# A change to a kernel

A Trainium2 kernel in Tile for eight cores. Each change is traced through the code before it is run; then its result is given, and at the end why.

## The inputs

From the reference program:

~~~python
D_MODEL = 1024
BATCH = 1
SEQ = 512
DEPTH = 1
N_HEADS = 8
HEAD_DIM = 64
ATT_WIDTH = N_HEADS * HEAD_DIM
LRU_WIDTH = 1024
LRU_BLOCKS = 8
LRU_BLOCK_DIM = LRU_WIDTH // LRU_BLOCKS
LRU_C = 8.0
CONV_WIDTH = 4
IN_PROJ = 3 * ATT_WIDTH + 2 * LRU_WIDTH
PL_DIM = 256
N_EXPERTS = 32
TOP_K = 4
D_EXPERT = 1024
SWIGLU_LIMIT = 7.0
SWIGLU_ALPHA = 1.702
Q_BLOCK = 128
MOE_BLOCK = 128
EPS = 1e-6
kernel_name = "hybrid_stickbreak_rglru_moe_block"
~~~

The reference program's inputs, by name, type and shape, before any split over the cores:

~~~text
x: bfloat16 [1, 512, 1024]
p: bfloat16 [1, 1, 512, 256]
norm_mix_g: bfloat16 [1, 1024]
w_in: bfloat16 [1, 1024, 3584]
conv_w: bfloat16 [1, 4, 1024]
conv_b: bfloat16 [1, 1024]
lru_wa: bfloat16 [1, 8, 128, 128]
lru_ba: bfloat16 [1, 1024]
lru_wx: bfloat16 [1, 8, 128, 128]
lru_bx: bfloat16 [1, 1024]
lru_lambda: bfloat16 [1, 1024]
w_att_out: bfloat16 [1, 512, 1024]
w_lru_out: bfloat16 [1, 1024, 1024]
w_merge: bfloat16 [1, 1024, 2048]
b_merge: bfloat16 [1, 2048]
w_out: bfloat16 [1, 1024, 1024]
norm_moe_g: bfloat16 [1, 1024]
w_router: bfloat16 [1, 1024, 32]
b_router: bfloat16 [1, 32]
w_gate_up: bfloat16 [1, 32, 1024, 2048]
b_gate_up: bfloat16 [1, 32, 2048]
w_down: bfloat16 [1, 32, 1024, 1024]
b_down: bfloat16 [1, 32, 1024]
norm_pl_g: bfloat16 [1, 1024]
w_pl_gate: bfloat16 [1, 1024, 1024]
b_pl_gate: bfloat16 [1, 1024]
w_pl_proj: bfloat16 [1, 256, 1024]
norm_pl_post_g: bfloat16 [1, 1024]
norm_final_g: bfloat16 [1024]
~~~

## The kernel

This version passes the check below.

~~~python
import contextlib
import concourse.bass as bass
import concourse.tile as tile
from concourse import mybir
ALL = ("core_a", "core_b", "hbm")
F16 = mybir.dt.float16
F32 = mybir.dt.float32
I32 = mybir.dt.int32
BF = mybir.dt.bfloat16
ACT = mybir.ActivationFunctionType
ALU = mybir.AluOpType
ENG = mybir.EngineType
P = 128
S = 512
D = 1024
CAP = 128
EPS = 1e-6
GROUPS = [list(range(8))]
NW = 11
def input_shard_spec():
    return {
        "conv_w": (None, None, ALL),
        "conv_b": (None, ALL),
        "lru_wa": (None, ALL, None, None),
        "lru_ba": (None, ALL),
        "lru_wx": (None, ALL, None, None),
        "lru_bx": (None, ALL),
        "lru_lambda": (None, ALL),
        "w_out": (None, ALL, None),
        "w_gate_up": (None, ALL, None, None),
        "b_gate_up": (None, ALL, None),
        "w_down": (None, ALL, None, None),
        "b_down": (None, ALL, None),
        "p": (None, None, ALL, None),
    }
def kernel(tc: tile.TileContext, ins: dict, outs: list) -> None:
    nc = tc.nc
    pid = nc.partition_id()
    ins = {k: h[tuple(slice(None) for _ in h.shape)] for k, h in ins.items()}
    outs = [h[tuple(slice(None) for _ in h.shape)] for h in outs]
    v, a, g, t = nc.vector, nc.scalar, nc.gpsimd, nc.tensor
    def all_gather(out_ap, in_ap, pattern, sizes=None):
        with tc.collective(replica_groups=GROUPS, shared_outs=[out_ap], sems=1) as cc:
            (recv,) = cc.sems
            inc = cc.remote_dma_broadcast_einops(out_ap, in_ap, remote_sem=recv, repeat=pattern, sizes=sizes)
            cc.wait_inc(recv, inc, acquire=[out_ap])
    def token_reduce_scatter(out, src, produce, parts):
        w = 4 // parts
        for i in range(parts):
            produce(range(w * i, w * i + w))
            o, x = out[16 * w * i:16 * w * (i + 1), :], src[:, w * i:w * i + w, :]
            with tc.collective(replica_groups=GROUPS, shared_outs=[o], shared_ins=[x], sems=1) as cc:
                inc = cc.remote_dma_broadcast_einops(o, x, remote_sem=cc.sems[0], reduce="R (S p) n f -> S (n p) f", op=ALU.add, sizes={"n": w})
                cc.wait_inc(cc.sems[0], inc, acquire=[o], acquire_for_writing=[x])
    with contextlib.ExitStack() as stack:
        const = stack.enter_context(tc.sbuf_pool(name="const", bufs=1))
        wexp = stack.enter_context(tc.sbuf_pool(name="wexp", bufs=1))
        ps = stack.enter_context(tc.psum_pool(name="ps", bufs=1))
        late = stack.enter_context(tc.sbuf_pool(name="late", bufs=1))
        pre_cm = tc.sbuf_pool(name="pre", bufs=1)
        pre = pre_cm.__enter__()
        def bank(dt=F32):
            return ps.tile([P, 2048 // mybir.dt.size(dt)], dt, tag="bank", bufs=8, name="bank")
        def warm(rhs, lhsT, n):
            o = bank()
            for _ in range(n):
                t.matmul(o[0:lhsT.shape[1], :], lhsT, rhs, start=True, stop=True)
        def after(*prior):
            st = contextlib.ExitStack()
            for p in prior:
                st.enter_context(tc.issue_after(p.ins))
            return st
        def act_tables(name, *prior):
            with after(*prior):
                return a.preload_act_table_set(name)
        chunks = [0]
        def chunk(shape=(P, 8, 512), dt=BF, name="w"):
            if name == "w":
                chunks[0] += 1
            if name.startswith("x") or NW < chunks[0] <= NW + 3:
                w = wexp.tile(list(shape), dt, tag="w3", bufs=3, name=name)
                return w
            return wexp.tile(list(shape), dt, tag="w", bufs=NW, name=name)
        xt = chunk((P, 4, D), BF, "xt")
        xr = ins["x"][0].rearrange("(n p) f -> p n f", p=P)
        for n in range(4):
            nc.sync.dma_start(out=xt[:, n, :], in_=xr[:, n, :])
        xs = chunk((P, 4, D), F16, "xs")
        xT = chunk((P, 8, S), F16, "xT")
        vr1 = pre.tile([18, P], BF, name="vr1")
        vr2 = pre.tile([112, P], BF, name="vr2")
        nc.sync.dma_start(out=vr1[0:8, :], in_=ins["norm_mix_g"][0].rearrange("(r c) -> r c", c=P))
        nc.scalar.dma_start(out=vr1[8:12, :], in_=ins["conv_w"][0])
        nc.scalar.dma_start(out=vr1[12:13, :], in_=ins["conv_b"])
        nc.scalar.dma_start(out=vr1[13:14, :], in_=ins["lru_ba"])
        bm = ins["b_merge"].rearrange("o (t r c) -> (o t) r c", t=2, c=P)
        nc.gpsimd.dma_start(out=vr1[14:15, :], in_=ins["lru_bx"])
        nc.gpsimd.dma_start(out=vr1[15:16, :], in_=ins["lru_lambda"])
        nc.gpsimd.dma_start(out=vr1[16:18, :], in_=bm[:, bass.ds(pid, 1), :].rearrange("t r c -> t (r c)"))
        ident = const.tile([P, P], F16, name="ident")
        identb = const.tile([P, P], BF, name="identb")
        ones = const.tile([P, P], F16, name="ones")
        negones = const.tile([P, P], F16, name="negones")
        negtri = const.tile([P, P], F16, name="negtri")
        trist = const.tile([P, P], F16, name="trist")
        iota1 = const.tile([P, CAP], F16, name="iota1")
        iota_f = const.tile([P, CAP], F32, name="iota_f")
        kc = const.tile([P, 4], F32, name="kc")
        g.memset(ones[:], 1.0)
        g.memset(kc[:, 0:1], -0.5)
        g.memset(kc[:, 1:2], 1e-18)
        g.affine_select(out=ident[:], in_=ones[:], compare_op=ALU.is_equal, fill=0.0, base=0, pattern=[[-1, P]], channel_multiplier=1)
        v.tensor_copy(identb[:], ident[:])
        mhalf = kc[:, 0:1]
        zt = const.tile([P, 512], F16, name="zt")
        v.memset(zt[:], 0.0)
        warm(zt[:], zt[:, 0:P], 15)
        win = ins["w_in"][0].rearrange("(k p) c -> p k c", p=P)
        wmg = ins["w_merge"][0].rearrange("(k p) c -> p k c", p=P)
        Wu = pre.tile([P, 8, P], BF, name="Wu")
        Wqk = pre.tile([P, 8, P], BF, name="Wqk")
        Wv = pre.tile([P, 8, 64], BF, name="Wv")
        Wg = pre.tile([P, 8, P], BF, name="Wg")
        Wma = pre.tile([P, 8, P], BF, name="Wma")
        Wml = pre.tile([P, 8, P], BF, name="Wml")
        Wa = pre.tile([P, P], BF, name="Wa")
        Wx = pre.tile([P, P], BF, name="Wx")
        Wao = pre.tile([P, 4, P], BF, name="Wao")
        Wlo = pre.tile([P, 8, P], BF, name="Wlo")
        Wo = pre.tile([P, D], BF, name="Wo")
        nc.sync.dma_start(out=Wu[:], in_=win[:, :, bass.ds(pid * 128 + 1536, 128)])
        nc.sync.dma_start(out=Wqk[:, :, 0:64], in_=win[:, :, bass.ds(pid * 64, 64)])
        nc.sync.dma_start(out=Wqk[:, :, 64:128], in_=win[:, :, bass.ds(pid * 64 + 512, 64)])
        nc.sync.dma_start(out=Wa[:], in_=ins["lru_wa"][0, 0])
        nc.sync.dma_start(out=Wx[:], in_=ins["lru_wx"][0, 0])
        nc.sync.dma_start(out=Wg[:], in_=win[:, :, bass.ds(pid * 128 + 2560, 128)])
        nc.sync.dma_start(out=Wv[:], in_=win[:, :, bass.ds(pid * 64 + 1024, 64)])
        nc.sync.dma_start(out=Wma[:], in_=wmg[:, :, bass.ds(pid * 128, 128)])
        nc.sync.dma_start(out=Wml[:], in_=wmg[:, :, bass.ds(pid * 128 + 1024, 128)])
        V = late.tile([P, 130], F32, name="V")
        vps = bank(BF)
        t.transpose(vps[:, 0:18], vr1[:], identb[0:18, 0:18])
        v.tensor_copy(V[:, 0:18], vps[:, 0:18])
        HB = late.tile([P, 4], F32, name="HB")
        v.tensor_scalar(HB[:, 0:2], V[:, 13:15], 0.5, None, ALU.mult)
        v.tensor_scalar(HB[:, 2:4], V[:, 16:18], 0.5, None, ALU.mult)
        ssq = pre.tile([P, 4], F32, name="ssq")
        rst = pre.tile([P, 4], F32, name="rst")
        tps = [bank(F16) for _ in range(4)]
        for n in range(4):
            if n % 2:
                a.activation(xs[:, n, :], xt[:, n, :], ACT.Square, accum_out=ssq[:, n:n + 1])
            else:
                v.scalar_tensor_tensor(xs[:, n, :], xt[:, n, :], 1.0, xt[:, n, :], ALU.mult, ALU.mult, accum_out=ssq[:, n:n + 1])
            v.tensor_scalar(rst[:, n:n + 1], ssq[:, n:n + 1], 1.0 / D, EPS, ALU.mult, ALU.add)
            lastpow = g.tensor_tensor(rst[:, n:n + 1], rst[:, n:n + 1], mhalf, ALU.pow)
            v.tensor_scalar(xs[:, n, :], xt[:, n, :], rst[:, n:n + 1], None, ALU.mult)
            for k in range(8):
                t.transpose(tps[k // 2][:, (k % 2) * 512 + n * P:(k % 2) * 512 + (n + 1) * P], xs[:, n, k * P:(k + 1) * P], ident[:])
        c2 = late.tile([P, 2], F32, name="c2")
        a.activation(c2[:, 1:2], V[:, 15:16], ACT.Softplus, scale=-1.0)
        v.tensor_scalar(c2[:, 0:1], c2[:, 1:2], 4.0, None, ALU.mult)
        v.tensor_scalar(c2[:, 1:2], c2[:, 1:2], -4.0, None, ALU.mult)
        for k in range(8):
            src = tps[k // 2][:, (k % 2) * 512:(k % 2) * 512 + 512]
            if k % 2:
                a.activation(xT[:, k, :], src, ACT.Copy, scale=V[:, k:k + 1])
            else:
                v.tensor_scalar(xT[:, k, :], src, V[:, k:k + 1], None, ALU.mult)
        wao = ins["w_att_out"][0].rearrange("(R m p) c -> R p m c", R=8, p=16)
        wlo = ins["w_lru_out"][0].rearrange("(R m p) c -> R p m c", R=8, p=16)
        xown = late.tile([64, D], BF, name="xown")
        wr = late.tile([P, 8, 32], BF, name="wr")
        brt = late.tile([64, 32], BF, name="brt")
        bpg = late.tile([1, D], BF, name="bpg")
        pt = late.tile([64, 256], BF, name="pt")
        gfin = late.tile([64, D], BF, name="gfin")
        plg = late.tile([64, D], F16, name="plg")
        fs = late.tile([64, 12], F32, name="fs")
        with tc.issue_after(lastpow.ins):
            for m in range(8):
                nc.gpsimd.dma_start(out=Wlo[:, m, :], in_=wlo[:, :, m, bass.ds(pid * 128, 128)])
            for m in range(4):
                nc.gpsimd.dma_start(out=Wao[:, m, :], in_=wao[:, :, m, bass.ds(pid * 128, 128)])
        g.memset(negones[:], -1.0)
        g.affine_select(out=negtri[:], in_=negones[:], compare_op=ALU.is_ge, fill=0.0, base=0, pattern=[[-1, P]], channel_multiplier=1)
        g.affine_select(out=trist[:], in_=ones[:], compare_op=ALU.is_gt, fill=0.0, base=0, pattern=[[1, P]], channel_multiplier=-1)
        g.iota(iota_f[:], pattern=[[1, CAP]], base=1, channel_multiplier=0, allow_small_or_imprecise_dtypes=True)
        g.tensor_copy(iota1[:], iota_f[:])
        nc.sync.dma_start(out=Wo[:], in_=ins["w_out"][0])
        gt = late.tile([P, 8, CAP], F16, name="gt")
        ut = late.tile([P, 8, CAP], F16, name="ut")
        yTs = [late.tile([P, 8, CAP], F16, name=f"yT{i}") for i in range(2)]
        for w in (gt, ut, *yTs):
            g.memset(w[:], 0.0)
        own = pre.tile([64, 3 * S], F16, name="own")
        gat = late.tile([P, 4, 3 * S], F16, name="gat", tag="gat")
        e2r = late.tile([64, D], F16, name="e2r")
        pay = late.tile([64, 1056], F16, name="pay")
        X = late.tile([P, 4, 3 * S], F16, name="X", tag="gat")
        Wgu = {}
        Wdn = {}
        held = {}
        def load_half(h):
            n, u = h // 2, h % 2
            e, part = n // 6, n % 6
            if u == 0:
                held[n] = chunk()
            w = held[n]
            k = slice(4 * u, 4 * u + 4)
            if 9 <= h < 32:
                dep = own[0:1, 2 * S - 1:3 * S:S] if h < 15 else (e2[0:1, 3, 511:1023:511] if h < 20 else pay[0:1, 1054:1056])
                g.tensor_copy(w[0:1, 0, u * 256:u * 256 + 2] if part < 4 else w[0:1, 4 * u, 0:2], dep)
            if part < 4:
                src = ins["w_gate_up"][0, e].rearrange("(k p) (u c) -> p k u c", p=P, u=2)[:, :, u, part * 256:(part + 1) * 256]
                nc.sync.dma_start(out=w[:, :, u * 256:(u + 1) * 256], in_=src)
                Wgu[e, part] = w
            else:
                hf = part - 4
                src = ins["w_down"][0, e].rearrange("(k p) c -> p k c", p=P)[:, k, hf * 512:(hf + 1) * 512]
                nc.sync.dma_start(out=w[:, k, :], in_=src)
                Wdn[e, hf] = w
        for h in range(6):
            load_half(h)
        nc.sync.dma_start(out=vr2[0:8, :], in_=ins["norm_moe_g"][0].rearrange("(r c) -> r c", c=P))
        nc.sync.dma_start(out=vr2[8:16, :], in_=ins["norm_pl_g"][0].rearrange("(r c) -> r c", c=P))
        nc.sync.dma_start(out=vr2[80:112, :], in_=ins["b_down"][0].rearrange("e (j c) -> (e j) c", c=P))
        nc.sync.dma_start(out=vr2[16:80, :], in_=ins["b_gate_up"][0].rearrange("e (j c) -> (e j) c", c=P))
        nc.sync.dma_start(out=xown[:], in_=ins["x"][0, bass.ds(pid * 64, 64), :])
        nc.sync.dma_start(out=wr[:], in_=ins["w_router"][0].rearrange("(k p) e -> p k e", p=P))
        nc.sync.dma_start(out=brt[:], in_=ins["b_router"].to_broadcast([64, 32]))
        nc.sync.dma_start(out=bpg[:], in_=ins["b_pl_gate"])
        nc.sync.dma_start(out=pt[:], in_=ins["p"][0, 0])
        nc.sync.dma_start(out=gfin[:], in_=ins["norm_final_g"].unsqueeze(0).to_broadcast([64, D]))
        for h in range(6, 9):
            load_half(h)
        def load_rest(lo, hi):
            for h in range(lo, hi):
                load_half(h)
        def proj(W):
            o = bank()
            for k in range(8):
                t.matmul(o[:], W[:, k, :], xT[:, k, :], start=(k == 0), stop=(k == 7))
            return o
        pu = proj(Wu)
        uc = pre.tile([P, S], F32, name="uc", tag="uca2")
        uch = pre.tile([P, S], F16, name="uch")
        v.tensor_scalar(uc[:], pu[:], V[:, 11:12], V[:, 12:13], ALU.mult, ALU.add)
        for j in range(2):
            sft = 3 - j
            v.scalar_tensor_tensor(uc[:, sft:S], pu[:, 0:S - sft], V[:, 8 + j:9 + j], uc[:, sft:S], ALU.mult, ALU.add)
        v.scalar_tensor_tensor(uch[:, 1:S], pu[:, 0:S - 1], V[:, 10:11], uc[:, 1:S], ALU.mult, ALU.add)
        v.tensor_copy(uch[:, 0:1], uc[:, 0:1])
        pqk = proj(Wqk)
        qT = pre.tile([64, S], F16, name="qT")
        kT = pre.tile([64, S], F16, name="kT")
        a.activation(qT[:], pqk[0:64, :], ACT.Copy, scale=0.125)
        a.copy(kT[:], pqk[64:128, :])
        sps = []
        for b in range(4):
            w = S - b * P
            pz = bank()
            t.matmul(pz[:, 0:w], kT[:, b * P:(b + 1) * P], qT[:, b * P:S], start=True, stop=True)
            sp = pre.tile([P, w], F16, name=f"sp{b}")
            last_sp = a.activation(sp[:], pz[:, 0:w], ACT.Softplus)
            v.tensor_tensor(sp[:, 0:P], sp[:, 0:P], trist[:], ALU.mult)
            sps.append(sp)
        prr = bank()
        t.matmul(prr[:], Wa[:], uch[:], start=True, stop=True)
        pii = bank()
        t.matmul(pii[:], Wx[:], uch[:], start=True, stop=True)
        pg = proj(Wg)
        tr = pre.tile([P, S], F32, name="tr")
        ti = pre.tile([P, S], F16, name="ti")
        tT = pre.tile([P, S], F32, name="tT")
        gl = pre.tile([P, S], F16, name="gl")
        at = pre.tile([P, S], F32, name="at")
        a2 = pre.tile([P, S], F32, name="a2", tag="uca2")
        hs = tr
        pre1 = act_tables("gelu_apprx_tanh_and_others", last_sp)
        with after(pre1):
            th = [a.activation(tr[:], prr[:], ACT.Tanh, bias=HB[:, 0:1], scale=0.5),
                  a.activation(tT[:], tr[:], ACT.Tanh, bias=c2[:, 0:1], scale=c2[:, 0:1]),
                  a.activation(ti[:], pii[:], ACT.Tanh, bias=HB[:, 1:2], scale=0.5),
                  a.activation(gl[:], pg[:], ACT.Gelu_apprx_tanh)]
        pre2 = act_tables("natural_log_exp_and_others", *th)
        with after(pre2):
            a.activation(at[:], tr[:], ACT.Exp, bias=c2[:, 1:2], scale=c2[:, 1:2])
        bt = pre.tile([P, S], F16, name="bt")
        rt_ = tT
        v.scalar_tensor_tensor(bt[:], ti[:], 1.0, uch[:], ALU.add, ALU.mult)
        v.tensor_tensor(a2[:], at[:], at[:], ALU.mult)
        v.scalar_tensor_tensor(a2[:], a2[:], 1.0, tT[:], ALU.add, ALU.mult)
        with after(pre2):
            a.activation(rt_[:], a2[:], ACT.Ln, bias=kc[:, 1:2])
            lexp = [a.activation(rt_[:], rt_[:], ACT.Exp, scale=-0.5)]
        v.tensor_tensor(a2[:], a2[:], rt_[:], ALU.mult)
        v.tensor_tensor(hs[:], a2[:], rt_[:], ALU.mult)
        v.tensor_tensor(a2[:], a2[:], bt[:], ALU.mult)
        v.scalar_tensor_tensor(a2[:], hs[:], 3.0, a2[:], ALU.subtract, ALU.mult)
        v.tensor_tensor_scan(hs[:], at[:], a2[:], 0.0, ALU.mult, ALU.add)
        for hf in range(2):
            v.tensor_tensor(own[:, hf * S:(hf + 1) * S], hs[hf * 64:(hf + 1) * 64, :], gl[hf * 64:(hf + 1) * 64, :], ALU.mult)
        pv = bank()
        for n in range(4):
            for k in range(8):
                t.matmul(pv[:, n * 64:(n + 1) * 64], xT[:, k, n * P:(n + 1) * P], Wv[:, k, :], start=(k == 0), stop=(k == 7))
        vv = pre.tile([P, 4, 64], F16, name="vv")
        v.tensor_copy(vv[:].rearrange("p a b -> p (a b)"), pv[:, 0:256])
        pat = bank()
        for b in range(4):
            w = S - b * P
            pw = bank()
            t.matmul(pw[:, 0:w], kT[:, b * P:(b + 1) * P], qT[:, b * P:S], start=True, stop=False)
            for c in range(b, 4):
                t.matmul(pw[:, (c - b) * P:w], (negtri if c == b else negones)[:], sps[c][:], start=False, stop=(c == 3))
            ww = pre.tile([P, S], F16, name="ww", tag="ww", bufs=2)
            with after(pre2):
                lexp.append(a.activation(ww[:, 0:w], pw[:, 0:w], ACT.Exp))
            v.tensor_tensor(ww[:, 0:P], ww[:, 0:P], trist[:], ALU.mult)
            t.matmul(pat[0:64, b * P:S], vv[:, b, :], ww[:, 0:w], start=(b == 0), stop=(b == 3))
        v.tensor_copy(own[:, 2 * S:3 * S], pat[0:64, :])
        pma = proj(Wma)
        pml = proj(Wml)
        ta = pre.tile([P, S], F16, name="ta")
        tl = pre.tile([P, S], F16, name="tl")
        pre3 = act_tables("exp_and_others", *lexp)
        with after(pre3):
            a.activation(ta[:], pma[:], ACT.Tanh, bias=HB[:, 2:3], scale=0.5)
            a.activation(tl[:], pml[:], ACT.Tanh, bias=HB[:, 3:4], scale=0.5)
        all_gather(gat[:], own[:], "R (n p) f -> S (R p) n f", sizes={"n": 4})
        load_rest(9, 15)
        warm(sps[0][:], trist[:], 16)
        v.tensor_scalar(tl[:], tl[:], -0.25, -0.25, ALU.mult, ALU.add)
        py = bank()
        for n in range(4):
            t.matmul(py[:], Wao[:, n, :], gat[:, n, 2 * S:3 * S], start=(n == 0), stop=(n == 3))
        m1 = uch
        m2 = bt
        mg = pre.tile([P, 4, 8, 16], F16, name="mg")
        v.scalar_tensor_tensor(m1[:], ta[:], 1.0, py[:], ALU.add, ALU.mult)
        py2 = bank()
        for hf in range(2):
            for n in range(4):
                t.matmul(py2[:], Wlo[:, hf * 4 + n, :], gat[:, n, hf * S:(hf + 1) * S], start=(hf + n == 0), stop=(hf + n == 4))
        v.tensor_tensor(m2[:], tl[:], py2[:], ALU.mult)
        v.tensor_tensor(mg[:], m1[:].rearrange("p (s n q) -> p n s q", s=8, n=4), m2[:].rearrange("p (s n q) -> p n s q", s=8, n=4), ALU.add)
        e2 = late.tile([P, 4, 3 * S], F16, name="e2", tag="gat")
        def out_proj(tiles):
            for n in tiles:
                for hf in range(2):
                    o = bank()
                    t.matmul(o[:], mg[:, n].rearrange("p s q -> p (s q)"), Wo[:, hf * 512:(hf + 1) * 512], start=True, stop=True)
                    if hf:
                        v.tensor_scalar(e2[:, n, hf * 512:(hf + 1) * 512], o[:], 0.5, None, ALU.mult)
                    else:
                        a.activation(e2[:, n, hf * 512:(hf + 1) * 512], o[:], ACT.Copy, scale=0.5)
        token_reduce_scatter(e2r, e2[:, :, 0:D], out_proj, 1)
        load_rest(15, 20)
        vps2 = bank(BF)
        t.transpose(vps2[:, 0:112], vr2[:], identb[0:112, 0:112])
        v.tensor_copy(V[:, 18:130], vps2[:, 0:112])
        wrg = late.tile([P, 8, 32], F16, name="wrg")
        v.tensor_tensor(wrg[:], wr[:], V[:, 18:26].unsqueeze(2).to_broadcast([P, 8, 32]), ALU.mult)
        h1 = late.tile([64, D], F32, name="h1")
        sc = late.tile([64, 8], F32, name="sc")
        jk = late.tile([64, D], F16, name="jk")
        for hf in range(2):
            c = slice(hf * 512, hf * 512 + 512)
            v.tensor_tensor(h1[:, c], xown[:, c], e2r[:, c], ALU.add)
            a.activation(jk[:, c], h1[:, c], ACT.Square, scale=1.0 / 32, accum_out=sc[:, hf:hf + 1])
        v.tensor_scalar(sc[:, 2:3], sc[:, 0:1], sc[:, 1:2], EPS, ALU.add, ALU.add)
        g.tensor_tensor(sc[:, 3:4], sc[:, 2:3], mhalf[0:64], ALU.pow)
        a.activation(pay[:, 0:512], h1[:, 0:512], ACT.Copy, scale=sc[:, 3:4])
        v.tensor_scalar(pay[:, 512:1024], h1[:, 512:1024], sc[:, 3:4], None, ALU.mult)
        x2T = late.tile([P, 8, 64], F16, name="x2T")
        tpx = bank(F16)
        for k in range(8):
            t.transpose(tpx[:, k * 64:(k + 1) * 64], pay[:, k * P:(k + 1) * P], ident[0:64, 0:64])
        v.tensor_copy(x2T[:].rearrange("p k q -> p (k q)"), tpx[:, 0:512])
        pl = bank()
        for k in range(8):
            t.matmul(pl[0:64, 0:32], x2T[:, k, :], wrg[:, k, :], start=(k == 0), stop=(k == 7))
        lg = late.tile([64, 32], F32, name="lg")
        m8 = late.tile([64, 8], F32, name="m8")
        ex = late.tile([64, 32], F32, name="ex")
        v.tensor_tensor(lg[:], pl[0:64, 0:32], brt[:], ALU.add)
        v.max(m8[:], lg[:])
        v.tensor_scalar(sc[:, 4:5], m8[:, 0:1], -1.0, None, ALU.mult)
        exps = a.activation(ex[:], lg[:], ACT.Exp, bias=sc[:, 4:5], scale=1.0)
        act_tables("sigmoid_and_others", exps)
        v.tensor_scalar(lg[:], lg[:], m8[:, 3:4], None, ALU.is_ge)
        v.scalar_tensor_tensor(ex[:], ex[:], 1.0, lg[:], ALU.mult, ALU.mult, accum_out=sc[:, 5:6])
        v.reciprocal(sc[:, 5:6], sc[:, 5:6])
        v.tensor_scalar(pay[:, 1024:1056], ex[:], sc[:, 5:6], None, ALU.mult)
        pre_cm.__exit__(None, None, None)
        mo = stack.enter_context(tc.sbuf_pool(name="moe", bufs=1))
        all_gather(X[:, :, 0:1056], pay[:], "R (n p) f -> S (R p) n f", sizes={"n": 4})
        load_rest(20, 48)
        warm(x2T[:].rearrange("p k q -> p (k q)"), trist[:], 13)
        Wpp = chunk()
        gpost = Wpp[0:64, 4:6, :].rearrange("p h c -> p (h c)")
        nc.sync.dma_start(out=Wpp[:, 0:4, :].rearrange("p (k h) c -> p k (h c)", h=2), in_=ins["w_pl_proj"][0].rearrange("(k p) c -> p k c", p=P))
        nc.sync.dma_start(out=gpost, in_=ins["norm_pl_post_g"].to_broadcast([64, D]))
        Wpg = []
        for hf in range(2):
            w = chunk()
            nc.sync.dma_start(out=w[:], in_=ins["w_pl_gate"][0].rearrange("(k p) c -> p k c", p=P)[:, :, hf * 512:(hf + 1) * 512])
            Wpg.append(w)
        G = mo.tile([P, 4, 4], F32, name="G")
        M = mo.tile([P, 4, 4], F16, name="M")
        v.tensor_copy(G[:], X[:, :, 1024:1056][:, :, bass.ds(pid * 4, 4)])
        v.tensor_scalar(M[:], G[:], 0.0, None, ALU.is_gt)
        pc = bank()
        for n in range(4):
            t.matmul(pc[:, 0:4], ones[:], M[:, n, :], start=(n == 0), stop=(n == 3))
        pp = bank()
        t.matmul(pp[:, 0:16], trist[:], M[:].rearrange("p n e -> p (n e)"), start=True, stop=False, skip_group_check=True)
        for n in range(3):
            for n2 in range(n + 1, 4):
                t.matmul(pp[:, n2 * 4:n2 * 4 + 4], ones[:], M[:, n, :], start=False, stop=(n == 2), skip_group_check=True)
        cnt = mo.tile([P, 4], I32, name="cnt")
        v.tensor_scalar(cnt[:], pc[:, 0:4], 16.0, float(CAP), ALU.max, ALU.min)
        pos1 = mo.tile([P, 4, 4], F32, name="pos1")
        v.scalar_tensor_tensor(pos1[:].rearrange("p n e -> p (n e)"), pp[:, 0:16], 1.0, M[:].rearrange("p n e -> p (n e)"), ALU.add, ALU.mult)
        Sel = mo.tile([P, 4, 4, CAP], BF, name="Sel")
        posh = mo.tile([P, 4, 4], F16, name="posh")
        v.tensor_copy(posh[:], pos1[:])
        SGT = mo.tile([P, 4, 4, P], F16, name="SGT")
        for e in range(4):
            v.tensor_tensor(Sel[:, :, e, :], iota1[:].unsqueeze(1).to_broadcast([P, 4, CAP]), posh[:, :, e:e + 1].to_broadcast([P, 4, CAP]), ALU.is_equal)
        rt, rv, ra = [], [], []
        def widths(e):
            val = nc.values_load(cnt[0:1, e:e + 1], engines=[ENG.PE, ENG.Activation, ENG.DVE], min_val=16, max_val=CAP,
                                 skip_runtime_bounds_check_because="clamped to [16, CAP] by the instruction that wrote it")
            for eng, lst in ((t, rt), (v, rv), (a, ra)):
                r = eng.shape_register(e)
                eng.move_shape([r], [[(1, val)]])
                lst.append(r)
        def gather(e):
            widths(e)
            xe = mo.tile([P, 8, CAP], BF, name="xe", tag="xe", bufs=4)
            for k4 in range(2):
                o = bank()
                for kk in range(4):
                    k = k4 * 4 + kk
                    for n in range(4):
                        t.matmul(o[:, kk * CAP:(kk + 1) * CAP].shape_from_register(rt[e]), X[:, n, k * P:(k + 1) * P],
                                 Sel[:, n, e, :].shape_from_register(rt[e]), start=(n == 0), stop=(n == 3))
                for kk in range(4):
                    k = k4 * 4 + kk
                    src = o[:, kk * CAP:(kk + 1) * CAP]
                    if kk % 2:
                        a.activation(xe[:, k, :].shape_from_register(ra[e]), src.shape_from_register(ra[e]), ACT.Copy, scale=V[:, 18 + k:19 + k])
                    else:
                        v.tensor_scalar(xe[:, k, :].shape_from_register(rv[e]), src.shape_from_register(rv[e]), V[:, 18 + k:19 + k], None, ALU.mult)
            return xe
        def scatter_weights(e):
            SG = mo.tile([P, 4, CAP], F16, name="SG", tag="SG", bufs=2)
            for n in range(4):
                v.tensor_scalar(SG[:, n, :], iota1[:], pos1[:, n, e:e + 1], G[:, n, e:e + 1], ALU.is_equal, ALU.mult)
            o = bank(F16)
            for n in range(4):
                t.transpose(o[:, n * P:(n + 1) * P], SG[:, n, :], ident[:])
            a.copy(SGT[:, e].rearrange("p n q -> p (n q)"), o[:, 0:512])
        def gate_up(e, xe):
            actT = mo.tile([P, 8, CAP], BF, name="actT", tag="actT", bufs=2)
            sg = mo.tile([P, 8, CAP], F16, name="sg", tag="sg", bufs=2)
            for j2 in range(4):
                W = Wgu[e, j2]
                o = bank()
                for q in range(4):
                    for k in range(8):
                        t.matmul(o[:, q * CAP:(q + 1) * CAP].shape_from_register(rt[e]), W[:, k, q * P:(q + 1) * P],
                                 xe[:, k, :].shape_from_register(rt[e]), start=(k == 0), stop=(k == 7))
                for q in range(2):
                    j = j2 * 2 + q
                    c = 34 + e * 16 + j
                    v.tensor_scalar(gt[:, j, :].shape_from_register(rv[e]), o[:, q * CAP:(q + 1) * CAP].shape_from_register(rv[e]),
                                    V[:, c:c + 1], 7.0, ALU.add, ALU.min)
                    a.activation(ut[:, j, :].shape_from_register(ra[e]), o[:, (q + 2) * CAP:(q + 3) * CAP].shape_from_register(ra[e]),
                                 ACT.Identity, bias=V[:, c + 8:c + 9])
                sl = slice(j2 * 2, j2 * 2 + 2)
                a.activation(sg[:, sl], gt[:, sl], ACT.Sigmoid, scale=1.702)
                v.tensor_scalar(ut[:, sl], ut[:, sl], 7.0, -7.0, ALU.min, ALU.max)
                v.tensor_tensor(sg[:, sl], sg[:, sl], gt[:, sl], ALU.mult)
                v.scalar_tensor_tensor(actT[:, sl], ut[:, sl], 1.0, sg[:, sl], ALU.add, ALU.mult)
            return actT
        ys = {}
        def down(e, actT):
            yT = yTs[e % 2]
            y = mo.tile([P, D], F16, name="y", tag="y", bufs=4)
            for hf in range(2):
                o = bank()
                for q in range(4):
                    for k in range(8):
                        t.matmul(o[:, q * CAP:(q + 1) * CAP].shape_from_register(rt[e]), Wdn[e, hf][:, k, q * P:(q + 1) * P],
                                 actT[:, k, :].shape_from_register(rt[e]), start=(k == 0), stop=(k == 7))
                for q in range(4):
                    d = hf * 4 + q
                    c = 98 + e * 8 + d
                    src = o[:, q * CAP:(q + 1) * CAP]
                    if q % 2:
                        a.activation(yT[:, d, :].shape_from_register(ra[e]), src.shape_from_register(ra[e]), ACT.Identity, bias=V[:, c:c + 1])
                    else:
                        v.tensor_scalar(yT[:, d, :].shape_from_register(rv[e]), src.shape_from_register(rv[e]), V[:, c:c + 1], None, ALU.add)
            o = bank(F16)
            for d in range(8):
                t.transpose(o[:, d * P:(d + 1) * P], yT[:, d, :], ident[:])
            for hf in range(2):
                (v.tensor_copy if hf else a.copy)(y[:, hf * 512:(hf + 1) * 512], o[:, hf * 512:(hf + 1) * 512])
            ys[e] = y
        e4r = e2r
        e4 = mo.tile([P, 4, D], F16, name="e4")
        xes = [gather(0), gather(1)]
        acts = [gate_up(0, xes[0])]
        scatter_weights(0)
        xes.append(gather(2))
        acts.append(gate_up(1, xes[1]))
        down(0, acts[0])
        scatter_weights(1)
        xes.append(gather(3))
        acts.append(gate_up(2, xes[2]))
        down(1, acts[1])
        scatter_weights(2)
        scatter_weights(3)
        down(2, acts[2])
        acts.append(gate_up(3, xes[3]))
        for n in range(4):
            for hf in range(2):
                o = bank()
                for i in range(3):
                    t.matmul(o[:], SGT[:, i, n, :], ys[i][:, hf * 512:(hf + 1) * 512], start=(i == 0), stop=(i == 2))
                (v.tensor_copy if hf else a.copy)(e4[:, n, hf * 512:(hf + 1) * 512], o[:])
        down(3, acts[3])
        def combine(tiles):
            for n in tiles:
                for hf in range(2):
                    o = bank()
                    dst = e4[:, n, hf * 512:(hf + 1) * 512]
                    if not hf:
                        t.matmul(o[:], ident[:], dst, start=True, stop=False)
                    t.matmul(o[:], SGT[:, 3, n, :], ys[3][:, hf * 512:(hf + 1) * 512], start=(hf == 1), stop=True)
                    if hf:
                        v.tensor_tensor(dst, o[:], dst, ALU.add)
                    else:
                        a.copy(dst, o[:])
        gs = mo.tile([64, D], F16, name="gs")
        token_reduce_scatter(e4r, e4[:, :, 0:D], combine, 2)
        ptT = mo.tile([P, 2, 64], BF, name="ptT")
        tb = bank(BF)
        for k in range(2):
            t.transpose(tb[:, k * 64:(k + 1) * 64], pt[:, k * P:(k + 1) * P], identb[0:64, 0:64])
        v.tensor_copy(ptT[:].rearrange("p k q -> p (k q)"), tb[:, 0:128])
        plv = X[0:64, 0, 0:D]
        for hf in range(2):
            o = bank()
            c = slice(hf * 512, hf * 512 + 512)
            for k in range(2):
                t.matmul(o[0:64, :], ptT[:, k, :], Wpp[:, 2 * k + hf, :], start=(k == 0), stop=(k == 1))
            v.tensor_copy(plv[:, c], o[0:64, :])
            a.activation(gs[:, c], o[0:64, :], ACT.Square, scale=1.0 / 32, accum_out=fs[:, hf:hf + 1])
        def rstd(i):
            v.tensor_scalar(fs[:, i + 2:i + 3], fs[:, i:i + 1], fs[:, i + 1:i + 2], EPS, ALU.add, ALU.add)
            g.tensor_tensor(fs[:, i + 3:i + 4], fs[:, i + 2:i + 3], mhalf[0:64], ALU.pow)
            return fs[:, i + 3:i + 4]
        r = rstd(0)
        v.scalar_tensor_tensor(plg[:], plv, r, gpost, ALU.mult, ALU.mult)
        warm(x2T[:].rearrange("p k q -> p (k q)"), trist[:], 40)
        hn = pay
        hg = mo.tile([64, D], F32, name="hg")
        jf = jk
        ob = pay[:, 0:1024].bitcast(BF)
        hnT = mo.tile([P, 8, 64], F16, name="hnT")
        for hf in range(2):
            c = slice(hf * 512, hf * 512 + 512)
            v.tensor_tensor(h1[:, c], h1[:, c], e4r[:, c], ALU.add)
            a.activation(jf[:, c], h1[:, c], ACT.Square, scale=1.0 / 32, accum_out=fs[:, 4 + hf:5 + hf])
        r = rstd(4)
        a.activation(hn[:, 0:512], h1[:, 0:512], ACT.Copy, scale=r)
        v.tensor_scalar(hn[:, 512:1024], h1[:, 512:1024], r, None, ALU.mult)
        tb2 = bank(F16)
        for k in range(8):
            t.transpose(tb2[:, k * 64:(k + 1) * 64], hn[:, k * P:(k + 1) * P], ident[0:64, 0:64])
        v.tensor_tensor(hnT[:], tb2[:, 0:512].rearrange("p (k q) -> p k q", k=8), V[:, 26:34].unsqueeze(2).to_broadcast([P, 8, 64]), ALU.mult)
        for hf in range(2):
            c = slice(hf * 512, hf * 512 + 512)
            o = bank()
            t.matmul(o[0:64, :], ones[0:1, 0:64], bpg[0:1, c], start=True, stop=False)
            for k in range(8):
                t.matmul(o[0:64, :], hnT[:, k, :], Wpg[hf][:, k, :], start=False, stop=(k == 7))
            a.activation(gs[:, c], o[0:64, :], ACT.Sigmoid)
            v.tensor_tensor(gs[:, c], gs[:, c], plg[:, c], ALU.mult)
            v.tensor_tensor(h1[:, c], h1[:, c], gs[:, c], ALU.add)
            a.activation(jf[:, c], h1[:, c], ACT.Square, scale=1.0 / 32, accum_out=fs[:, 8 + hf:9 + hf])
        for hf in range(2):
            c = slice(hf * 512, hf * 512 + 512)
            v.tensor_tensor(hg[:, c], h1[:, c], gfin[:, c], ALU.mult)
        r = rstd(8)
        a.activation(ob[:, 0:512], hg[:, 0:512], ACT.Copy, scale=r)
        v.tensor_scalar(ob[:, 512:1024], hg[:, 512:1024], r, None, ALU.mult)
        oall = chunk((P, 4, D), BF, "oall")
        all_gather(oall[:], ob, "R (n p) f -> S (R p) n f", sizes={"n": 4})
        osrc = outs[0][0].rearrange("(R n p) f -> R p n f", R=8, n=4)
        for n in range(4):
            (nc.scalar if n % 2 else nc.sync).dma_start(out=osrc[:, :, n, :], in_=oall[:, n, :])
~~~

## The check

Each version is built for the chip and then run in the instruction-level simulator with its race detector on. The run must end, and the outputs must be finite and agree with the reference within bounds. A version can fail by a data race, a semaphore race, a deadlock, NaN or inf, wrong values, a read of memory that it has not written, or a refusal by the build. The simulator fills memory that was never written with NaN and refuses most reads of bytes that still belong to an earlier tile. Tile gives a tile its slot at its first write; tiles of one tag take their slots in the order in which the code first writes them, while other ready work may be reordered; a deadlock over slots is found when the kernel is built.

## Change 1, to the kernel above

~~~diff
--- before.py
+++ after.py
@@ -421,6 +421,10 @@
                 t.matmul(pp[:, n2 * 4:n2 * 4 + 4], ones[:], M[:, n, :], start=False, stop=(n == 2), skip_group_check=True)
         cnt = mo.tile([P, 4], I32, name="cnt")
         v.tensor_scalar(cnt[:], pc[:, 0:4], 16.0, float(CAP), ALU.max, ALU.min)
+        cmax = mo.tile([P, 1], F32, name="cmax")
+        v.tensor_reduce(cmax[:], pc[:, 0:4], mybir.AxisListType.X, ALU.max)
+        cmi = mo.tile([P, 1], I32, name="cmi")
+        v.tensor_copy(cmi[:], cmax[:])
         pos1 = mo.tile([P, 4, 4], F32, name="pos1")
         v.scalar_tensor_tensor(pos1[:].rearrange("p n e -> p (n e)"), pp[:, 0:16], 1.0, M[:].rearrange("p n e -> p (n e)"), ALU.add, ALU.mult)
         Sel = mo.tile([P, 4, 4, CAP], BF, name="Sel")
@@ -533,6 +537,53 @@
                     t.matmul(o[:], SGT[:, i, n, :], ys[i][:, hf * 512:(hf + 1) * 512], start=(i == 0), stop=(i == 2))
                 (v.tensor_copy if hf else a.copy)(e4[:, n, hf * 512:(hf + 1) * 512], o[:])
         down(3, acts[3])
+        def overflow():
+            Gp = mo.tile([P, 4, 4], F32, name="Gp")
+            v.tensor_scalar(Gp[:], pos1[:], float(CAP), None, ALU.is_gt)
+            v.tensor_tensor(Gp[:], Gp[:], G[:], ALU.mult)
+            xf = chunk((P, 8, S), BF, "w_xf")
+            for k in range(8):
+                o = bank(F16)
+                for n in range(4):
+                    t.transpose(o[:, n * P:(n + 1) * P], X[:, n, k * P:(k + 1) * P], ident[:])
+                v.tensor_scalar(xf[:, k, :], o[:, 0:S], V[:, 18 + k:19 + k], None, ALU.mult)
+            af = chunk((P, 8, S), BF, "w_af")
+            sf = chunk((P, 4, S), F16, "w_sf")
+            for e in range(4):
+                for part in range(4):
+                    W = chunk((P, 8, 512), BF, "w_f")
+                    for u in range(2):
+                        src = ins["w_gate_up"][0, e].rearrange("(k p) (u c) -> p k u c", p=P, u=2)[:, :, u, part * 256:(part + 1) * 256]
+                        nc.sync.dma_start(out=W[:, :, u * 256:(u + 1) * 256], in_=src)
+                    for q in range(2):
+                        j = part * 2 + q
+                        c = 34 + e * 16 + j
+                        og, ou = bank(), bank()
+                        for k in range(8):
+                            t.matmul(og[:], W[:, k, q * P:(q + 1) * P], xf[:, k, :], start=(k == 0), stop=(k == 7))
+                        for k in range(8):
+                            t.matmul(ou[:], W[:, k, (q + 2) * P:(q + 3) * P], xf[:, k, :], start=(k == 0), stop=(k == 7))
+                        v.tensor_scalar(sf[:, 0, :], og[:], V[:, c:c + 1], 7.0, ALU.add, ALU.min)
+                        a.activation(sf[:, 2, :], sf[:, 0, :], ACT.Sigmoid, scale=1.702)
+                        v.tensor_scalar(sf[:, 1, :], ou[:], V[:, c + 8:c + 9], 7.0, ALU.add, ALU.min)
+                        v.tensor_scalar(sf[:, 1, :], sf[:, 1, :], -7.0, None, ALU.max)
+                        v.tensor_tensor(sf[:, 2, :], sf[:, 2, :], sf[:, 0, :], ALU.mult)
+                        v.scalar_tensor_tensor(af[:, j, :], sf[:, 1, :], 1.0, sf[:, 2, :], ALU.add, ALU.mult)
+                brow = chunk((1, D), BF, "w_b")
+                nc.sync.dma_start(out=brow[:], in_=ins["b_down"][0, e:e + 1, :])
+                for hf in range(2):
+                    W = chunk((P, 8, 512), BF, "w_f")
+                    nc.sync.dma_start(out=W[:], in_=ins["w_down"][0, e].rearrange("(k p) c -> p k c", p=P)[:, :, hf * 512:(hf + 1) * 512])
+                    for n in range(4):
+                        o = bank()
+                        t.matmul(o[:], ones[0:1, 0:P], brow[0:1, hf * 512:(hf + 1) * 512], start=True, stop=False)
+                        for k in range(8):
+                            t.matmul(o[:], af[:, k, n * P:(n + 1) * P], W[:, k, :], start=False, stop=(k == 7))
+                        dst = e4[:, n, hf * 512:(hf + 1) * 512]
+                        v.scalar_tensor_tensor(dst, o[:], Gp[:, n, e:e + 1], dst, ALU.mult, ALU.add)
+        over = nc.values_load(cmi[0:1, 0:1], min_val=0, max_val=S, skip_runtime_bounds_check_because="a count of at most S tokens")
+        with tc.If(over > CAP):
+            overflow()
         def combine(tiles):
             for n in tiles:
                 for hf in range(2):
~~~

### Trace

1. Hunks in order.
 - Hunk 1 adds `cmax` [P,1] F32 and `cmi` [P,1] I32 in pool `mo`. It reads `pc[:, 0:4]` in PSUM with a reduce, then casts.
 - Hunk 2 adds `overflow()`: `Gp` in `mo`; chunks `w_xf`, `w_af`, `w_sf`, `w_f`, `w_b`; banks of tag `bank`; reads of `X`, `V`, `G`, `pos1`; a read-modify-write of `e4`.
 - It then adds a `values_load` of `cmi[0:1, 0:1]` and `tc.If(over > CAP)`, placed between `down(3, acts[3])` and `combine`.

2. Hunk 1: are the bytes written, and are the operands legal? `pc[:, 0:4]` is written by four matmuls of `ones` against `M[:, n, :]`, n = 0 to 3, one accumulation group closed by `stop=(n == 3)`. Each partition therefore holds the four expert counts. The reduce runs on the Vector engine along the free axis from one PSUM input, with an F32 output in SBUF, so no narrow accumulation arises. `v.tensor_copy(cmi[:], cmax[:])` casts integers of at most 512, which are exact. The positional order (out, in, axis, op) of `tensor_reduce` appears nowhere else in the printed code, so that signature rests on the builder.

3. Space is tight, so it is added in bytes per partition, with tiles rounded to 32.
 - `const`: seven 256 B tiles, plus 512, 32 and 1024, gives 3360.
 - `wexp`: 14 slots of 8192 gives 114688.
 - `late`: 42592, with the shared `gat` tag at 12288.
 - `mo` before the change: 50656, led by `xe` 8192, `y` 8192, `e4` 8192, and 4096 each for `Sel`, `SGT`, `actT`, `sg`, `hg`.
 - The sum is 211296. The new tiles add 32 + 32 + 64, giving 211424.
 The Trainium skill's SBUF page leaves about 208 KiB usable, 212992 B. About 1.5 KiB remains. `pre` is closed before `mo` opens and is smaller, at about 43 KB.

4. Which tag do the new chunks take? The test is `name.startswith("x") or NW < chunks[0] <= NW + 3`. All new names start with "w_", and only `name == "w"` increments the counter. The counter stands at 24 expert chunks plus `Wpp` and two `Wpg`, so 27, and 11 < 27 <= 14 is false. All go to tag `w`, 11 slots of 8192 B. The largest new tile is (P,8,512) BF, 8192 B; `w_sf` is 4096 B and `w_b` 2048 B. No slot grows.

5. Can tag `w` run out and deadlock? `Wpp`, `Wpg[0]` and `Wpg[1]` are first written before the branch and last read after it, so 3 slots stay taken. The 21 expert tiles of this tag have their last readers in `gate_up` and `down`, all before the branch in code order. That leaves 8 slots.
 - First trip: `xf` takes one, then W for e=0 part 0, then `sf`, then `af`. Seven are now held counting the three outside, and 4 remain beside the current W.
 - Middle trip, e=1: four `w_f`, one `brow`, two `w_f`. Each W's last matmul precedes the next W's need; `brow` lives through both `hf` loops. At most `xf`, `af`, `sf`, `brow` and one W must be live, 5 of 8.
 - Last trip, e=3, hf=1: `af`, `brow` and the current W, 3 of 8.
 `oall` comes after `xf`, `af` and `sf` are dead. A strict ring would meet `Wpp`'s live slot at the ninth new tile, but slots are allocated from a free pool, so no wait on a later reader follows.

6. PSUM: does the branch need more than 8 banks? `og, ou = bank(), bank()` takes no slot until the first matmul into each. `og` is filled by eight matmuls, `ou` by eight more, and both are drained by the Vector engine. Two live banks suffice. Earlier banks, such as the F16 transpose bank of `down(3)`, are read by copies that do not depend on the branch. Each group has its own tile and hence its own bank, so no `first_mm` clears a neighbour's bits.

7. Does the value reach every engine that branches? The earlier load names `engines=[ENG.PE, ENG.Activation, ENG.DVE]`; this one names none. The branch body uses Tensor, Vector, Scalar and Sync. What the default covers is not printed; an unnamed list reads as all engines. `cmi` is written long before by `v.tensor_copy`, and Tile orders that read. The bounds 0 to S=512 hold the true maximum of 512.

8. Contents if the branch runs. Transposes `X[:, n, k*P:(k+1)*P]` F16 with `ident` F16 into `bank(F16)`: 4 × 128 elements make 512 columns, matching `xf[:, k, :]`. `X` columns 0:1024 were written by the gather and are overwritten (`plv`) only after the branch. For q=0, part=3: j=6, c=34+16e+6; gate columns `q*P` and up columns `(q+2)*P` match the `u*256` layout. Clamping of the up half is add, min 7, then max -7, and of the gate half add, min 7, both equal to `gate_up`. `sf[:, 3, :]` is never written and never read.

9. Down half: `ones[0:1, 0:P]` F16 against `brow` BF, one partition, opens the group; eight matmuls add to it in F32. The final op reads PSUM `o` and SBUF `dst`, so only one PSUM tensor input, with `Gp[:, n, e:e+1]` F32 as a pointer scalar. `e4[:, n, ...]` was fully written by the i<3 loop for n 0 to 3 and both halves. `b_down` is sharded on experts, so local rows e = 0 to 3 exist.

10. Are tokens counted twice? `Sel` matches positions 1 to 128 against `iota1`. `Gp` keeps `pos1 > 128`. The sets are disjoint, and expert 3's first 128 positions still come from `combine`. With the branch taken the result is complete.

11. Branch not taken: is anything after it dependent on a tile written only inside? `combine` reads `e4`, `SGT` and `ys`, all written outside. 512 tokens × 4 / 32 gives 64 per expert on average, and the passing version drops positions over 128 yet agrees, so the skip path is likely. `Gp`, `xf`, `af` and `sf` have no reader outside.

12. Ordering around the `If`. `token_reduce_scatter` shares `e4[:, w*i:w*i+w, :]` only after `produce`, hence after the branch. Cores may branch differently, but no collective or remote semaphore sits inside it. Tile generates the semaphores across the conditional, so a skipped body leaves no hand-written wait. The only activation inside is Sigmoid, and the `sigmoid_and_others` preload follows the softmax exp.

13. Weighing: no certain fault appears. The riskiest new access is the body's use of tag `w` while `Wpp` and `Wpg` are live, closed by 5 required tiles in 8 free slots. Behind it stand the unprinted `tensor_reduce` signature and slot release inside a conditional (a build-time deadlock or refusal). The forecast is a pass, with deadlock as the next candidate.

Verdict before the run: it passes the check (chance of passing: 70 in 100).

### Result

The version deadlocked.

~~~text
concourse.bass_interp.DeadlockException: Deadlock detected!
Tile w_xf_2095 (needed by I-2091, BassTileConditionalBlock from kernel.py::585) is waiting for a slot of tag 'w' of pool 'wexp' (bufs=11); only 3 of that tag's slots are held (by w_723, w_726, w_728), but this control-flow block can't start until as many are free as its body uses.
If the tiles on a line above must be live at the same time, raise bufs= for their tag or give some of them another tag.
Core 0, ins I-3340, InstMatmult from kernel.py::593 deadlocked waiting for instruction I-3258, InstTensorScalarPtr from kernel.py::583 to complete in instruction I-3340
Core 0, ins I-3340, InstMatmult from kernel.py::593 deadlocked waiting for instruction I-3328, InstMatmult from kernel.py::579 to start in instruction I-3340
Core 0, ins I-3341, InstMatmult from kernel.py::594 deadlocked waiting for instruction I-3328, InstMatmult from kernel.py::579 to start in instruction I-3341
Core 0, ins I-3341, InstMatmult from kernel.py::594 deadlocked waiting for instruction I-3340, InstMatmult from kernel.py::593 to start in instruction I-3341
Core 0, ins I-3342, InstTensorCopy from kernel.py::598 deadlocked waiting for instruction I-3341, InstMatmult from kernel.py::594 to complete in instruction I-3342
Core 0, ins I-3342, InstTensorCopy from kernel.py::598 deadlocked waiting for instruction I-3258, InstTensorScalarPtr from kernel.py::583 to complete in instruction I-3342
Core 0, ins I-3342, InstTensorCopy from kernel.py::598 deadlocked waiting for instruction I-3340, InstMatmult from kernel.py::593 to complete in instruction I-3342
Core 0, ins I-3342, InstTensorCopy from kernel.py::598 deadlocked waiting for instruction I-3328, InstMatmult from kernel.py::579 to start in instruction I-3342
Core 0, ins I-3344, InstMatmult from kernel.py::594 deadlocked waiting for instruction I-3340, InstMatmult from kernel.py::593 to start in instruction I-3344
[cut]
~~~

## Trying a fix

The message says that the conditional block cannot start until as many slots of tag `w` are free as its body uses, while `w_723`, `w_726` and `w_728` hold 3 of 11; these are likely `Wpp` and the two `Wpg` tiles, written before the branch and read after it. The body makes 3 + 4 * (4 + 1 + 2) = 31 tiles of the tag through `chunk`, so it likely claims all 11 slots, with 8 free. Step 5 counted only the 5 that must be live. The added lines `W = chunk((P, 8, 512), BF, "w_f")` and `brow = chunk(...)` inside the expert loop set it off. A repair must make at most 8 tiles there. Reusing fixed tiles does so within the tight space, whereas raising `bufs` costs 8192 B a slot.

~~~diff
--- before.py
+++ after.py
@@ -550,7 +550,9 @@
             af = chunk((P, 8, S), BF, "w_af")
             sf = chunk((P, 4, S), F16, "w_sf")
+            Ws = [chunk((P, 8, 512), BF, "w_f") for _ in range(2)]
+            brow = chunk((1, D), BF, "w_b")
             for e in range(4):
                 for part in range(4):
-                    W = chunk((P, 8, 512), BF, "w_f")
+                    W = Ws[part % 2]
                     for u in range(2):
                         src = ins["w_gate_up"][0, e].rearrange("(k p) (u c) -> p k u c", p=P, u=2)[:, :, u, part * 256:(part + 1) * 256]
@@ -570,8 +572,7 @@
                         v.tensor_tensor(sf[:, 2, :], sf[:, 2, :], sf[:, 0, :], ALU.mult)
                         v.scalar_tensor_tensor(af[:, j, :], sf[:, 1, :], 1.0, sf[:, 2, :], ALU.add, ALU.mult)
-                brow = chunk((1, D), BF, "w_b")
                 nc.sync.dma_start(out=brow[:], in_=ins["b_down"][0, e:e + 1, :])
                 for hf in range(2):
-                    W = chunk((P, 8, 512), BF, "w_f")
+                    W = Ws[hf]
                     nc.sync.dma_start(out=W[:], in_=ins["w_down"][0, e].rearrange("(k p) c -> p k c", p=P)[:, :, hf * 512:(hf + 1) * 512])
                     for n in range(4):
~~~

The body now makes six tiles of tag `w`: `xf`, `af`, `sf`, two weight tiles and `brow`. Six fit in the 8 free slots even if every tile counts as a slot. Each reload of a weight tile or `brow` waits for its earlier matmuls, which Tile orders, and no space is added. The body still uses tag `bank` many times, but no bank is live across the branch. The unnamed engine list and the conditional itself remain possible hidden faults; a pass is likelier. Chance of passing: 77 in 100.

The patched version passed the check.

The pass confirms that six tag `w` tiles fit; it does not show whether the branch ran, and the patched version was not run on a chip. The patch cures the fault for the check, giving up weight prefetch beyond two tiles. "A repair must make at most 8 tiles there" is false: loading `Wpp` and `Wpg` after the branch would free their slots, and names starting with "x" for the weight tiles and `brow` would move them to tag `w3`, none of whose slots is held across the branch. Neither alternative was run.

## Why change 1 failed

A conditional block is scheduled as one unit, and it starts only when as many slots of a tag are free as its body uses. The message states this rule. Slots that tiles hold across the block are not available to it, and their readers come after the block, so neither side moves.

The exact demand is not printed. The patched body still makes 104 `bank` tiles with `bufs=8` and passes, so a block's demand on a tag does not exceed that tag's `bufs`: for tag `w` in the failing version it was above 8 and at most 11.

The later lines of the message, matmuls and a copy in `combine`, are followers. In the kernel before the change no conditional block existed, so the same live tiles blocked nothing.

On a chip. The build stops while the instructions are being ordered, so no program exists and nothing reaches a chip.

The trace in hindsight. Step 5 failed. It reached the right tag and the right three live tiles, then closed with "5 of 8" and "slots are allocated from a free pool, so no wait on a later reader follows". It counted peak liveness inside the branch, as in straight-line code. `with tc.If(over > CAP):` called for asking what the block must find free before it starts.

Step 6 used the same wrong measure for PSUM: "Two live banks suffice" counts liveness, while the body makes 8 + 4 × 24 = 104 `bank` tiles. It did no harm, because no bank written before the branch has a reader after it.

Step 13 listed slot release inside a conditional as a residual risk but leaned on the same figure of 5 in 8.

Step 11 inferred that the skip path is likely because the passing version agrees; no count of this input is printed, so the run does not show it. The byte total in step 3 recounts correctly.

To carry over. When a Tile conditional block takes tiles from a tag with slots held across it, count every tile its body makes, loop trips included and up to the tag's `bufs`, against the free slots, as a safe bound; peak liveness inside the body is not the measure.
